# A change to a kernel

A Trainium2 kernel in Tile. Each change is traced through the code before it is run; then its result is given, and at the end why.

## The inputs

From the reference program:

~~~python
D_MODEL = 1024
BATCH = 1
SEQ = 1024
DEPTH = 2
N_MIXERS = 2
EXPAND = 2
D_INNER = EXPAND * D_MODEL
RMS_EPS = 1e-6
GLA_HEADS = 4
GLA_DK = D_MODEL // 2
GLA_DV = D_INNER
GLA_HEAD_K = GLA_DK // GLA_HEADS
GLA_HEAD_V = GLA_DV // GLA_HEADS
GLA_GATE_RANK = 16
GLA_GATE_NORMALIZER = 16.0
GLA_CHUNK = 64
GLA_PROJ = 2 * GLA_DK + 2 * GLA_DV + GLA_GATE_RANK
SSD_HEAD_DIM = 64
SSD_HEADS = D_INNER // SSD_HEAD_DIM
SSD_GROUPS = 8
SSD_HEADS_PER_GROUP = SSD_HEADS // SSD_GROUPS
SSD_STATE = 128
SSD_CONV = 4
SSD_CHUNK = 64
SSD_CONV_DIM = D_INNER + 2 * SSD_GROUPS * SSD_STATE
SSD_PROJ = D_INNER + SSD_CONV_DIM + SSD_HEADS
N_GLA = (DEPTH + 1) // 2
N_SSD = DEPTH // 2
kernel_name = "hybrid_gla_mamba2_interleaved"
_drawn_inputs = setup_inputs
def setup_inputs(seed: int = 0) -> dict:
    key = jax.random.key(seed)
    ks = jax.random.split(key, 17)
    f32 = jnp.float32
    def normal(k, shape, scale):
        return jax.random.normal(k, shape, f32) * scale
    x = jax.random.normal(ks[0], (BATCH, SEQ, D_MODEL), f32)
    norm_w = 1.0 + normal(ks[1], (DEPTH, D_MODEL), 0.02)
    gla_in_proj = normal(ks[2], (N_GLA, D_MODEL, GLA_PROJ), D_MODEL ** -0.5)
    gla_gate_up = normal(ks[3], (N_GLA, GLA_GATE_RANK, GLA_DK), GLA_GATE_RANK ** -0.5)
    gla_gate_bias = normal(ks[4], (N_GLA, GLA_DK), 0.1)
    gla_head_norm = 1.0 + normal(ks[5], (N_GLA, GLA_HEAD_V), 0.02)
    gla_out_proj = normal(ks[6], (N_GLA, GLA_DV, D_MODEL), GLA_DV ** -0.5)
    ssd_in_proj = normal(ks[7], (N_SSD, D_MODEL, SSD_PROJ), D_MODEL ** -0.5)
    ssd_conv_w = normal(ks[8], (N_SSD, SSD_CONV, SSD_CONV_DIM), SSD_CONV ** -0.5)
    ssd_conv_b = normal(ks[9], (N_SSD, SSD_CONV_DIM), 0.02)
    dt0 = jnp.exp(jax.random.uniform(ks[10], (N_SSD, SSD_HEADS), f32, np.log(1e-3), np.log(1e-1)))
    ssd_dt_bias = dt0 + jnp.log(-jnp.expm1(-dt0))
    ssd_a_log = jnp.log(jax.random.uniform(ks[11], (N_SSD, SSD_HEADS), f32, 1.0, 16.0))
    ssd_d = 1.0 + normal(ks[12], (N_SSD, SSD_HEADS), 0.02)
    ssd_gate_norm = 1.0 + normal(ks[13], (N_SSD, D_INNER), 0.02)
    ssd_out_proj = normal(ks[14], (N_SSD, D_INNER, D_MODEL), D_INNER ** -0.5)
    final_norm = 1.0 + normal(ks[15], (D_MODEL,), 0.02)
    return {"x": x, "norm_w": norm_w,
            "gla_in_proj": gla_in_proj, "gla_gate_up": gla_gate_up, "gla_gate_bias": gla_gate_bias,
            "gla_head_norm": gla_head_norm, "gla_out_proj": gla_out_proj,
            "ssd_in_proj": ssd_in_proj, "ssd_conv_w": ssd_conv_w, "ssd_conv_b": ssd_conv_b,
            "ssd_dt_bias": ssd_dt_bias, "ssd_a_log": ssd_a_log, "ssd_d": ssd_d,
            "ssd_gate_norm": ssd_gate_norm, "ssd_out_proj": ssd_out_proj,
            "final_norm": final_norm}
def setup_inputs(seed=0):
    import zlib
    import numpy as np
    out = dict(_drawn_inputs(seed))
    spreads = {}
    factors = {'gla_head_norm': 4.342,
     'ssd_conv_b': 2.975,
     'ssd_d': 7.284,
     'ssd_gate_norm': 4.284,
     'final_norm': 2.861}
    for name, (base, spread) in spreads.items():
        noise = np.random.default_rng([zlib.crc32(name.encode()), seed]).standard_normal(out[name].shape)
        drawn = base * np.exp(spread * noise) if base else spread * noise
        out[name] = __import__('jax').numpy.asarray(drawn.astype(out[name].dtype))
    for name, factor in factors.items():
        out[name] = (out[name] * factor).astype(out[name].dtype)
    return out
~~~

## The kernel

This version passes the check below.

~~~python
from contextlib import ExitStack
import numpy as np
import concourse.bass as bass
import concourse.tile as tile
from concourse import mybir
from concourse._compat import with_exitstack
from concourse.masks import make_identity
F32 = mybir.dt.float32
F32R = mybir.dt.float32r
U8 = mybir.dt.uint8
AF = mybir.ActivationFunctionType
ALU = mybir.AluOpType
P = 128
T = 512
NT = 2
D = 1024
KB = D // P
NC = T // P
EPS = 1e-6
NTMP = 8
LN_EXP = "natural_log_exp_and_others"
GH = 4
DI = 2048
LEVELS = (32, 16, 8, 4, 2, 1)
SG = 8
C_NORM = 0
C_FIN = C_NORM + 16
C_GB = C_FIN + 8
C_HN = C_GB + 4
C_CW = C_HN + 4
C_CB = C_CW + 128
C_GN = C_CB + 32
C_DS = C_GN + 16
C_DTB = C_DS + 16
C_AL = C_DTB + 1
N_PAR = C_AL + 1
@with_exitstack
def hybrid_kernel(ctx: ExitStack, tc: tile.TileContext, xT, w_in0, w_gk, w_up, w_out0,
                  w_in1, w_dt, w_out1, par, masks, tri, out):
    nc = tc.nc
    V, A, G, PE = nc.vector, nc.scalar, nc.gpsimd, nc.tensor
    dma = nc.sync.dma_start
    def pool(name, bufs, **k):
        return ctx.enter_context(tc.tile_pool(name=name, bufs=bufs, **k))
    cst = pool("cst", 1)
    sb = pool("sb", 1)
    psp = pool("psp", 4, space=bass.MemoryType.PSUM)
    psm = pool("psm", 4, space=bass.MemoryType.PSUM)
    dram = pool("dram", 1, space=bass.MemoryType.DRAM)
    cnt = [0]
    def tl(tag, bufs, shape=(P, T), dt=F32):
        cnt[0] += 1
        return sb.tile(list(shape), dt, name=f"{tag}_{cnt[0]}", tag=tag, bufs=bufs)
    def ps(tag):
        cnt[0] += 1
        return (psp if tag == "pp" else psm).tile([P, T], F32, name=f"{tag}_{cnt[0]}", tag=tag)
    def tmp(n=P):
        t = tl("t", NTMP)
        return t[:] if n == P else t[0:n, :]
    def c3(ap, w=P):
        return ap.rearrange("p (n w) -> p n w", w=w)
    pr = cst.tile([P, N_PAR], F32, name="pr")
    dma(pr[:], par)
    ident = cst.tile([P, P], F32, name="ident")
    make_identity(nc, ident)
    ones = cst.tile([P, P], F32, name="ones")
    G.memset(ones[:], 1.0)
    one = ones[:, 0:1]
    msk = cst.tile([P, len(LEVELS) + 1, 64], U8, name="msk")
    trim = cst.tile([P, P], F32, name="trim")
    idd = cst.tile([64, 32], F32, name="idd")
    idr = cst.tile([64, 32], F32R, name="idr")
    onr = cst.tile([P, P], F32R, name="onr")
    V.tensor_copy(onr[:], ones[:])
    ea_log = cst.tile([32, 1], F32, name="ea_log")
    halo = cst.tile([P, 32, 3], F32, name="halo")
    a64 = cst.tile([P, NC, 64], F32, name="a64")
    at = cst.tile([P, NC, P], F32, name="at")
    def late_constants():
        mskf = tmp()
        dma(mskf[:, 0:7 * 64], masks)
        dma(trim[:], tri)
        G.memset(a64[:], 0.0)
        G.memset(at[:], 0.0)
        V.tensor_copy(msk[:].rearrange("p s w -> p (s w)"), mskf[:, 0:7 * 64])
        V.tensor_tensor(idd[:], ident[0:64, 0:32], ident[0:64, 32:64], op=ALU.add)
        V.tensor_copy(idr[:], idd[:])
        A.activation(ea_log[:], pr[0:32, C_AL:C_AL + 1], AF.Exp)
    def col(c, n=P):
        return pr[0:n, c:c + 1]
    x1 = [[dram.tile([P, T], F32, name=f"x1_{k}_{t}") for t in range(NT)] for k in range(KB)]
    S_carry = [dram.tile([P, T], F32, name=f"S_{h}") for h in range(GH)]
    a_cum = [dram.tile([32, T], F32, name=f"a_cum_{t}") for t in range(NT)]
    H_carry = [dram.tile([P, 256], F32, name=f"H_{g}") for g in range(SG)]
    def xsrc(layer, k, t):
        return x1[k][t][:] if layer else xT[k, :, t * T:(t + 1) * T]
    RAWS, SPLIT = 3, 4
    units = []
    raws, parts = {}, {}
    pend = []
    pos = [0]
    END = object()
    def prefetch(i):
        for n in range(len(parts), min(len(raws), i + SPLIT)):
            w, prep = units[n][1], units[n][3:]
            hi = tl("wh", 5, dt=F32R)
            lo = tl("wl", 5, dt=F32R)
            A.copy(hi[:, 0:w], raws[n][:, 0:w])
            G.tensor_tensor(lo[:, 0:w], raws[n][:, 0:w], hi[:, 0:w].bitcast(F32), op=ALU.subtract)
            parts[n] = prep[0](hi, lo) if prep else (hi, lo)
        for n in range(len(raws), min(len(units), len(parts) + RAWS)):
            src, w = units[n][:2]
            raws[n] = tl("wraw", RAWS)
            dma(raws[n][:, 0:w], src)
    def flush():
        while pend:
            pend.pop(0)()
    def run(n, sides):
        for _ in range(n):
            i = pos[0]
            prefetch(i)
            after = list(pend)
            pend.clear()
            units[i][2](*parts[i])
            for f in after:
                f()
            pos[0] += 1
            for s in list(sides):
                s[2] += s[1]
                while s[2] >= 1 and s in sides:
                    s[2] -= 1
                    if next(s[0], END) is END:
                        sides.remove(s)
    def drain(g):
        for _ in g:
            pass
    def mm3(o, lh, ll, rh, rl, first, last):
        PE.matmul(o, lh, rh, start=first, stop=False)
        PE.matmul(o, lh, rl, start=False, stop=False)
        PE.matmul(o, ll, rh, start=False, stop=last)
    def rows_units(src, rh, rl, evac):
        box = []
        def half(hf):
            def f(wh, wl):
                if hf == 0:
                    box.append(ps("pp"))
                for k in range(4):
                    ks = slice(k * P, (k + 1) * P)
                    mm3(box[0][:], wh[:, ks], wl[:, ks], rh[4 * hf + k], rl[4 * hf + k],
                        hf == 0 and k == 0, hf == 1 and k == 3)
                if hf == 1:
                    pend.append(lambda: evac(box[0]))
            return f
        for hf in range(2):
            units.append((src[:, hf * T:(hf + 1) * T], T, half(hf)))
    def small_unit(src, m, rh, rl, evac):
        def prep(wh, wl):
            w2 = tl("w2", 1, (P, KB, 64), F32R)
            for i, w in enumerate((wh, wl)):
                V.tensor_copy(w2[:, :, i * m:(i + 1) * m], c3(w[:, 0:KB * m].bitcast(F32), m))
            return (w2,)
        def f(w2):
            o = ps("pp")
            for k in range(KB):
                PE.matmul(o[0:2 * m, :], w2[:, k, 0:2 * m], rh[k], start=(k == 0), stop=False)
                PE.matmul(o[0:2 * m, :], w2[:, k, 0:2 * m], rl[k], start=False, stop=(k == KB - 1))
            pend.append(lambda: evac(o))
        units.append((src, KB * m, f, prep))
    def rstd_steps(ssum, n, box):
        hi, lo = tl("t", NTMP, dt=F32R)[:], tl("t", NTMP, dt=F32R)[:]
        A.copy(hi, ssum)
        V.tensor_tensor(lo, ssum, hi.bitcast(F32), op=ALU.subtract)
        p = ps("mb")
        PE.matmul(p[:], onr[:], hi, start=True, stop=False)
        PE.matmul(p[:], onr[:], lo, start=False, stop=True)
        yield
        v, l = tmp(), tmp()
        V.tensor_scalar(v, p[:], 1.0 / n, EPS, op0=ALU.mult, op1=ALU.add)
        A.activation(l, v, AF.Ln)
        A.activation(l, l, AF.Exp, scale=-0.5)
        r = tl("rstd", 2)[:]
        V.tensor_tensor(v, v, l, op=ALU.mult)
        V.scalar_tensor_tensor(v, v, -0.5, l, op0=ALU.mult, op1=ALU.mult)
        V.scalar_tensor_tensor(r, v, 1.5, l, op0=ALU.add, op1=ALU.mult)
        box.append(r)
        yield
    def square_into(ss, src, first, eng):
        if first:
            A.activation(ss, src, AF.Square)
        else:
            sq = tmp()
            A.activation(sq, src, AF.Square)
            eng.tensor_tensor(ss, ss, sq, op=ALU.add)
    def loader(layer, t):
        tiles = []
        if layer == 0 and t == 0:
            return lambda k: accs[k]
        def get(k):
            while len(tiles) < min(KB, k + 3):
                tiles.append(tl("xn", 3))
                dma(tiles[-1][:], xsrc(layer, len(tiles) - 1, t))
            return tiles[k][:]
        return get
    def norm_stats(layer, t, box):
        get = loader(layer, t)
        get(0)
        ss = tl("ss", 3)[:]
        for k in range(KB):
            x = get(k)
            square_into(ss, x, k == 0, V)
            yield
        yield from rstd_steps(ss, D, box)
    def norm_apply(layer, t, box, rh, rl):
        get = loader(layer, t)
        get(0)
        r = box[0]
        for k in range(KB):
            x = get(k)
            h = tmp()
            V.scalar_tensor_tensor(h, x, col(C_NORM + layer * KB + k), r, op0=ALU.mult, op1=ALU.mult)
            a = tl(f"hh{k}", 1, dt=F32R)[:]
            b = tl(f"hl{k}", 1, dt=F32R)[:]
            A.copy(a, h)
            V.tensor_tensor(b, h, a.bitcast(F32), op=ALU.subtract)
            rh.append(a)
            rl.append(b)
            if k % 2:
                yield
    accs = {}
    def load_acc(t):
        for k in range(KB):
            accs[k] = tl(f"acc{k}", 1)[:]
            dma(accs[k], xsrc(0, k, t))
            if t:
                yield
    class Gla:
        def __init__(self, t):
            self.t = t
            self.rh, self.rl = [], []
            self.q, self.k, self.v, self.g, self.y = {}, {}, {}, {}, {}
        def gk(self):
            def evac(o):
                low = tmp(32)
                A.copy(low, o[0:32, :])
                st = tl("stp", 2, (96, T), F32R)
                V.tensor_copy(st[0:32, :], low)
                V.tensor_tensor(st[32:64, :], low, st[0:32, :].bitcast(F32), op=ALU.subtract)
                V.tensor_copy(st[64:96, :], low)
                self.low = st[:]
            small_unit(w_gk, 16, self.rh, self.rl, evac)
        def qkv(self, h):
            base = h * 10
            rh, rl = self.rh, self.rl
            def eq(o):
                self.q[h] = tl("m0", 2)[:]
                A.mul(self.q[h], o[:], 128.0 ** -0.5)
            def ek(o):
                self.k[h] = tl("m1", 2)[:]
                A.copy(self.k[h], o[:])
            rows_units(w_in0[base], rh, rl, eq)
            rows_units(w_in0[base + 1], rh, rl, ek)
            banks = []
            def vrow(kb):
                def f(wh, wl):
                    if kb == 0:
                        banks.extend(ps("pp") for _ in range(NC))
                    for c in range(NC):
                        cs = slice(c * P, (c + 1) * P)
                        o = banks[c][:]
                        PE.matmul(o, rh[kb][:, cs], wh[:], start=(kb == 0), stop=False)
                        PE.matmul(o, rh[kb][:, cs], wl[:], start=False, stop=False)
                        PE.matmul(o, rl[kb][:, cs], wh[:], start=False, stop=(kb == KB - 1))
                    if kb == KB - 1:
                        def evac():
                            self.v[h] = []
                            for c in range(NC):
                                vt = tl("v", 6)[:]
                                if c % 2:
                                    V.tensor_copy(vt, banks[c][:])
                                else:
                                    A.copy(vt, banks[c][:])
                                self.v[h].append(vt)
                        pend.append(evac)
                return f
            for kb in range(KB):
                units.append((w_in0[base + 2 + kb // 2][:, (kb % 2) * T:(kb % 2 + 1) * T], T, vrow(kb)))
        def gate(self, h):
            self.g[h] = []
            def eg(o):
                g = tl("sg", 4)[:]
                A.copy(g, o[:])
                self.g[h].append(g)
            for vb in range(4):
                rows_units(w_in0[h * 10 + 6 + vb], self.rh, self.rl, eg)
        def outp(self, h):
            t = self.t
            def unit(fb):
                def f(wh, wl):
                    yh, yl = self.y[h]
                    o = ps("pp")
                    for k in range(4):
                        ks = slice(k * P, (k + 1) * P)
                        mm3(o[:], wh[:, ks], wl[:, ks], yh[k], yl[k], k == 0, k == 3)
                    def evac():
                        V.tensor_tensor(accs[fb], o[:], accs[fb], op=ALU.add)
                        if h == GH - 1:
                            pend.append(lambda: dma(x1[fb][t][:], accs[fb]))
                    pend.append(evac)
                return f
            for fb in range(KB):
                i = (h // 2) * KB + fb
                units.append((w_out0[i][:, (h % 2) * T:(h % 2 + 1) * T], T, unit(fb)))
        def mixer(self, h):
            t = self.t
            q, k = self.q[h], self.k[h]
            wraw = tl("wupr", 1, (96, P))
            dma(wraw[:], w_up[:, h * P:(h + 1) * P])
            wup = tl("wup", 2, (96, P), F32R)
            V.tensor_copy(wup[:], wraw[:])
            V.tensor_tensor(wup[64:96, :], wraw[64:96, :], wup[64:96, :].bitcast(F32), op=ALU.subtract)
            S = None
            if t:
                S = tl("x", 4)[:]
                dma(S, S_carry[h][:])
            yield
            z = ps("mb")
            PE.matmul(z[:], wup[:], self.low, start=True, stop=True)
            yield
            m, l = tmp(), tmp()
            A.activation(l, z[:], AF.Abs, bias=col(C_GB + h))
            V.tensor_scalar(m, z[:], col(C_GB + h), 0.0, op0=ALU.add, op1=ALU.min)
            A.activation(l, l, AF.Exp, scale=-1.0)
            A.activation(l, l, AF.Ln, bias=one)
            b = tl("m2", 1)[:]
            for c in range(NC):
                cs = slice(c * P, (c + 1) * P)
                V.tensor_tensor_scan(b[:, cs], m[:, cs], l[:, cs], 0.0, op0=ALU.add, op1=ALU.subtract)
            yield
            bc = c3(b)
            dec = tl("decg", 2, (P, NC))
            A.activation(dec[:].unsqueeze(2), bc[:, :, P - 1:P], AF.Exp, scale=1.0 / 16)
            kd = tmp()
            V.tensor_tensor(c3(kd), bc[:, :, P - 1:P].to_broadcast([P, NC, P]), bc, op=ALU.subtract)
            A.activation(kd, kd, AF.Exp, scale=1.0 / 16)
            V.tensor_tensor(kd, k, kd, op=ALU.mult)
            yield
            qd = tl("x", 4)[:]
            A.activation(qd, b, AF.Exp, scale=1.0 / 16)
            V.tensor_tensor(qd, q, qd, op=ALU.mult)
            def level(s):
                w = 2 * s
                bv = c3(b, w)
                d = tmp()
                dv = c3(d, w)
                V.tensor_tensor(dv, bv, bv[:, :, s - 1:s].to_broadcast([P, T // w, w]), op=ALU.subtract)
                A.activation(dv[:, :, 0:s], dv[:, :, 0:s], AF.Exp, scale=-1.0 / 16)
                A.activation(dv[:, :, s:w], dv[:, :, s:w], AF.Exp, scale=1.0 / 16)
                V.tensor_tensor(dv[:, :, 0:s], c3(k, w)[:, :, 0:s], dv[:, :, 0:s], op=ALU.mult)
                V.tensor_tensor(dv[:, :, s:w], c3(q, w)[:, :, s:w], dv[:, :, s:w], op=ALU.mult)
                return d
            lv64 = level(64)
            yield
            ptk = ps("mb")
            for c in range(NC):
                cs = slice(c * P, (c + 1) * P)
                PE.transpose(ptk[:, cs], kd[:, cs], ident[:])
            p64 = ps("mb")
            for c in range(NC):
                PE.matmul(p64[0:64, c * 64:(c + 1) * 64], lv64[:, c * P:c * P + 64],
                          lv64[:, c * P + 64:(c + 1) * P], start=True, stop=True)
            lev = [level(LEVELS[0])]
            yield
            ktok = tl("ktok", 1)[:]
            A.copy(ktok, ptk[:])
            A.copy(at[0:64, :, 64:P], c3(p64[0:64, 0:NC * 64], 64))
            lev.append(level(LEVELS[1]))
            yield
            sets = list(LEVELS) + [0]
            for i in range(0, len(sets), 2):
                pg = ps("mb")
                two = sets[i:i + 2]
                for slot, s in enumerate(two):
                    lt, rt = (lev[i + slot],) * 2 if s else (k, q)
                    for c in range(NC):
                        for hh in range(2):
                            cs = slice(c * P + hh * 64, c * P + hh * 64 + 64)
                            PE.matmul(pg[hh * 64:hh * 64 + 64, slot * 256 + c * 64:slot * 256 + (c + 1) * 64],
                                      lt[:, cs], rt[:, cs], start=True, stop=True)
                for s in sets[i + 2:i + 4]:
                    if s:
                        lev.append(level(s))
                yield
                for slot in range(len(two)):
                    V.copy_predicated(
                        a64[:], msk[:, i + slot, :].unsqueeze(1).to_broadcast([P, NC, 64]),
                        c3(pg[:, slot * 256:(slot + 1) * 256], 64))
                if i + 2 < len(sets):
                    yield
            A.copy(at[0:64, :, 0:64], a64[0:64, :, :])
            A.copy(at[64:P, :, 64:P], a64[64:P, :, :])
            yield
            v = self.v[h]
            o = tl("o", 1, (P, 2, NC, 256))
            o = o[:].rearrange("p a c w -> p (a c w)").rearrange("p (b w) -> p b w", b=4)
            nst = NC - 1 if t == NT - 1 else NC
            def state(c):
                if c < nst:
                    p = ps("mb")
                    PE.matmul(p[:], ktok[:, c * P:(c + 1) * P], v[c], start=True, stop=True)
                    return p
            pst = state(0)
            yield
            for c in range(NC):
                cs = slice(c * P, (c + 1) * P)
                po = ps("mb")
                for vb in range(4):
                    vs = slice(vb * P, (vb + 1) * P)
                    if S is not None:
                        PE.matmul(po[:, vs], S[:, vs], qd[:, cs], start=True, stop=False)
                    PE.matmul(po[:, vs], v[c][:, vs], at[:, c, :], start=(S is None), stop=True)
                if c < nst:
                    Sn = tl("x", 4)[:]
                    if S is None:
                        V.tensor_copy(Sn, pst[:])
                    else:
                        V.scalar_tensor_tensor(Sn, S, dec[:, c:c + 1], pst[:], op0=ALU.mult, op1=ALU.add)
                    S = Sn
                    if c == NC - 1:
                        dma(S_carry[h][:], S)
                pst = state(c + 1)
                yield
                A.copy(o[:, :, cs], c3(po[:]))
            yield
            ss = tl("ss", 3)[:]
            for vb in range(4):
                square_into(ss, o[:, vb, :], vb == 0, G)
                if vb % 2:
                    yield
            yield
            box = []
            yield from rstd_steps(ss, 512, box)
            for g in self.g[h]:
                A.activation(g, g, AF.Silu)
            A.preload_act_table_set(LN_EXP)
            yh, yl = [], []
            self.y[h] = yh, yl
            for vb in range(4):
                u = tmp()
                V.scalar_tensor_tensor(u, o[:, vb, :], col(C_HN + vb), box[0], op0=ALU.mult, op1=ALU.mult)
                G.tensor_tensor(u, u, self.g[h][vb], op=ALU.mult)
                yield
                a = tl("yh", 6, dt=F32R)[:]
                c = tl("yl", 6, dt=F32R)[:]
                A.copy(a, u)
                V.tensor_tensor(c, u, a.bitcast(F32), op=ALU.subtract)
                yh.append(a)
                yl.append(c)
    class Ssd:
        def __init__(self, t):
            self.t = t
            self.rh, self.rl = [], []
            self.b, self.c, self.x, self.z, self.y, self.r = {}, {}, {}, {}, {}, []
        def dt(self):
            def evac(o):
                self.s1 = tmp(64)
                A.copy(self.s1, o[0:64, :])
            small_unit(w_dt, 32, self.rh, self.rl, evac)
        def steps(self):
            self.gss = tl("ss", 3)[:]
            yield
            yield
            px = ps("mb")
            PE.matmul(px[0:32, :], idd[:], self.s1, start=True, stop=True)
            yield
            bias = col(C_DTB, 32)
            m, e, u, l = (tmp(32) for _ in range(4))
            A.activation(e, px[0:32, :], AF.Abs, bias=bias)
            V.tensor_scalar(m, px[0:32, :], bias, 0.0, op0=ALU.add, op1=ALU.max)
            A.activation(e, e, AF.Exp, scale=-1.0)
            yield
            V.tensor_scalar(u, e, 1.0, None, op0=ALU.add)
            A.activation(l, u, AF.Ln)
            V.scalar_tensor_tensor(u, u, -1.0, e, op0=ALU.add, op1=ALU.subtract)
            A.activation(e, l, AF.Exp, scale=-1.0)
            yield
            V.tensor_tensor(u, u, e, op=ALU.mult)
            V.tensor_tensor(l, l, u, op=ALU.subtract)
            dt = m
            V.tensor_tensor(dt, l, m, op=ALU.add)
            ac, wd = e, u
            V.tensor_scalar(l, dt, ea_log[:], -1.0, op0=ALU.mult, op1=ALU.mult)
            for c in range(NC):
                cs = slice(c * P, (c + 1) * P)
                V.tensor_tensor_scan(ac[:, cs], ones[0:32, 0:1].to_broadcast([32, P]), l[:, cs], 0.0,
                                     op0=ALU.mult, op1=ALU.add)
            dma(a_cum[self.t][:], ac)
            acs = tl("stp", 2, (96, T), F32R)[0:64, :]
            self.acs = acs
            V.tensor_copy(acs[0:32, :], ac)
            V.tensor_tensor(acs[32:64, :], ac, acs[0:32, :].bitcast(F32), op=ALU.subtract)
            V.tensor_tensor(c3(wd), c3(ac)[:, :, P - 1:P].to_broadcast([32, NC, P]), c3(ac), op=ALU.subtract)
            A.activation(wd, wd, AF.Exp)
            yield
            V.tensor_tensor(wd, wd, dt, op=ALU.mult)
            ex = tl("dcx", 1, (64, 32, NC), F32R)
            V.tensor_tensor(ex[:], idd[:].unsqueeze(2).to_broadcast([64, 32, NC]),
                            c3(acs.bitcast(F32))[:, :, P - 1].unsqueeze(1).to_broadcast([64, 32, NC]),
                            op=ALU.mult)
            yield
            pt = ps("mb")
            for c in range(NC):
                cs = slice(c * P, (c + 1) * P)
                for j, src in enumerate((ac, dt, wd)):
                    o = (c * 3 + j) * 32
                    PE.transpose(pt[:, o:o + 32], src[:, cs], ident[0:32, 0:32])
            pd = ps("mb")
            PE.matmul(pd[:, 0:32 * NC], onr[0:64, :], ex[:].rearrange("p h c -> p (h c)"), start=True, stop=True)
            yield
            tok = tl("tok", 2, (P, NC, 3, 32))
            V.tensor_copy(tok[:].rearrange("p c j h -> p (c j h)"), pt[:, 0:NC * 96])
            self.tok = tok
            self.dec = tl("dec", 2, (P, 32, NC))
            A.activation(self.dec[:].rearrange("p h c -> p (h c)"), pd[:, 0:32 * NC], AF.Exp)
        def conv(self, si, o, dst):
            t = self.t
            raw = tl("raw", 2, (P, T + 3))
            if t == 0:
                G.memset(raw[:, 0:3], 0.0)
            else:
                G.tensor_copy(raw[:, 0:3], halo[:, si, :])
            A.copy(raw[:, 3:], o[:])
            A.activation(dst, o[:], AF.Identity, bias=col(C_CB + si), scale=col(C_CW + 3 * 32 + si))
            for j in range(3):
                V.scalar_tensor_tensor(dst, raw[:, j:j + T], col(C_CW + j * 32 + si), dst,
                                       op0=ALU.mult, op1=ALU.add)
            if t == 0:
                G.tensor_copy(halo[:, si, :], raw[:, T:T + 3])
        def group(self, g, n0=0, n1=6):
            rh, rl = self.rh, self.rl
            if n0 == 0:
                self.x[g], self.z[g] = [], []
            def eb(o):
                self.b[g] = tl("m0", 2)[:]
                self.conv(16 + g, o, self.b[g])
            def ec(o):
                self.c[g] = tl("m1", 2)[:]
                self.conv(24 + g, o, self.c[g])
            def ex(o):
                x = tl("x", 4)[:]
                self.conv(2 * g + len(self.x[g]), o, x)
                self.x[g].append(x)
            def ez(o):
                z = tl("sg", 4)[:]
                A.copy(z, o[:])
                self.z[g].append(z)
            for i in range(n0, n1):
                rows_units(w_in1[g * 6 + i], rh, rl, (eb, ec, ex, ex, ez, ez)[i])
        def outp(self, j, fbs=range(KB)):
            t = self.t
            def unit(fb):
                def f(wh, wl):
                    o = ps("pp")
                    for k in range(4):
                        ks = slice(k * P, (k + 1) * P)
                        yh, yl = self.y[4 * j + k]
                        mm3(o[:], wh[:, ks], wl[:, ks], yh, yl, k == 0, k == 3)
                    if j == 3:
                        x = tl("xn", 3)
                        dma(x[:], xsrc(1, fb, t))
                    def evac():
                        if j == 0:
                            accs[fb] = tl(f"acc{fb}", 1)[:]
                            A.copy(accs[fb], o[:])
                            return
                        a = accs[fb]
                        V.tensor_tensor(a, o[:], a, op=ALU.add)
                        if j < 3:
                            return
                        V.tensor_tensor(a, a, self.r[0], op=ALU.mult)
                        V.tensor_tensor(a, a, x[:], op=ALU.add)
                        if fb == 0:
                            self.fss = tl("ss", 3)[:]
                        square_into(self.fss, a, fb == 0, V)
                    pend.append(evac)
                return f
            for fb in fbs:
                i = (j // 2) * KB + fb
                units.append((w_out1[i][:, (j % 2) * T:(j % 2 + 1) * T], T, unit(fb)))
        def mixer(self, g):
            t, tok, dec = self.t, self.tok, self.dec
            Bt, Ct, X, Z = self.b[g], self.c[g], self.x[g], self.z[g]
            H = [None]
            if t:
                H[0] = tl("Hw", 4, (P, 256))[:]
                dma(H[0], H_carry[g][:])
            def bcast(i):
                CD = [tl("v", 6)[:] for _ in range(2)]
                for hh in range(2):
                    h = 4 * g + 2 * i + hh
                    dma(CD[hh], a_cum[t][h:h + 1, :].to_broadcast([P, T]))
                return CD
            def decays(i, CD):
                M = []
                for hh in range(2):
                    h = 4 * g + 2 * i + hh
                    m = tl("v", 6)[:]
                    for c in range(NC):
                        cs = slice(c * P, (c + 1) * P)
                        V.tensor_scalar(m[:, cs], CD[hh][:, cs], tok[:, c, 0, h:h + 1], 0.0,
                                        op0=ALU.subtract, op1=ALU.min)
                    A.activation(CD[hh], CD[hh], AF.Exp)
                    M.append(m)
                return M
            def exps(M, CD):
                for hh in range(2):
                    A.activation(M[hh], M[hh], AF.Exp)
                    G.tensor_tensor(CD[hh], Ct, CD[hh], op=ALU.mult)
            def outputs(i, M, CD):
                py = ps("mb")
                for c in range(NC):
                    cs = slice(c * P, (c + 1) * P)
                    for part in range(2):
                        for hh in range(2):
                            fs = slice((2 * i + hh) * 64, (2 * i + hh + 1) * 64)
                            o = py[hh * 64:(hh + 1) * 64, cs]
                            if part == 0:
                                if H[c] is not None:
                                    PE.matmul(o, H[c][:, fs], CD[hh][:, cs], start=True, stop=False)
                            else:
                                PE.matmul(o, xdt[:, c, fs], M[hh][:, cs], start=(H[c] is None), stop=True)
                return py
            def gated(i, py):
                kb = 2 * g + i
                y = tmp()
                V.scalar_tensor_tensor(y, X[i], col(C_DS + kb), py[:], op0=ALU.mult, op1=ALU.add)
                G.tensor_tensor(y, y, Z[i], op=ALU.mult)
                return y
            def operand(i, y):
                kb = 2 * g + i
                a = tl("yh", 6, dt=F32R)[:]
                b = tl("yl", 6, dt=F32R)[:]
                A.mul(a, y, col(C_GN + kb))
                V.scalar_tensor_tensor(b, y, col(C_GN + kb), a.bitcast(F32), op0=ALU.mult, op1=ALU.subtract)
                square_into(self.gss, y, kb == 0, G)
                self.y[kb] = (a, b)
            CD = bcast(0)
            for s in (Bt, Ct, *X):
                A.activation(s, s, AF.Silu)
            yield
            for s in Z:
                A.activation(s, s, AF.Silu)
            A.preload_act_table_set(LN_EXP)
            yield
            pcb, pb = ps("mb"), ps("mb")
            for c in range(NC):
                cs = slice(c * P, (c + 1) * P)
                PE.matmul(pcb[:, cs], Bt[:, cs], Ct[:, cs], start=True, stop=True)
            for c in range(NC):
                cs = slice(c * P, (c + 1) * P)
                PE.transpose(pb[:, cs], Bt[:, cs], ident[:])
            M = decays(0, CD)
            yield
            px = [ps("mb") for _ in range(2)]
            for i in range(2):
                for c in range(NC):
                    cs = slice(c * P, (c + 1) * P)
                    PE.transpose(px[i][:, cs], X[i][:, cs], ident[:])
            cbm = tl("m2", 1)[:]
            V.tensor_tensor(c3(cbm), c3(pcb[:]), trim[:].unsqueeze(1).to_broadcast([P, NC, P]), op=ALU.mult)
            btok = tl("ktok", 1)[:]
            A.copy(btok, pb[:])
            exps(M, CD)
            yield
            xx = tl("o", 1, (P, 2, NC, 256))
            xdt, xde = xx[:, 0], xx[:, 1]
            for dst, j in ((xde, 2), (xdt, 1)):
                for i in range(2):
                    h0 = 4 * g + 2 * i
                    V.tensor_tensor(dst[:, :, i * P:(i + 1) * P].rearrange("p c (h f) -> p c h f", h=2),
                                    px[i][:].rearrange("p (c h f) -> p c h f", c=NC, h=2),
                                    tok[:, :, j, h0:h0 + 2].unsqueeze(3).to_broadcast([P, NC, 2, 64]), op=ALU.mult)
            yield
            nst = NC - 1 if t == NT - 1 else NC
            pst = [ps("mb") for _ in range(2)]
            for c in range(nst):
                PE.matmul(pst[c // 2][:, (c % 2) * 256:(c % 2 + 1) * 256], btok[:, c * P:(c + 1) * P], xde[:, c, :],
                          start=True, stop=True)
            for hh in range(2):
                V.tensor_tensor(M[hh], M[hh], cbm, op=ALU.mult)
            yield
            CD1 = bcast(1)
            for c in range(nst):
                s = pst[c // 2][:, (c % 2) * 256:(c % 2 + 1) * 256]
                Hn = tl("Hw", 4, (P, 256))[:]
                if H[c] is None:
                    V.tensor_copy(Hn, s)
                else:
                    V.tensor_tensor(c3(Hn, 64), c3(H[c], 64),
                                    dec[:, 4 * g:4 * g + 4, c:c + 1].to_broadcast([P, 4, 64]), op=ALU.mult)
                    V.tensor_tensor(Hn, Hn, s, op=ALU.add)
                H.append(Hn)
                if c == NC - 1:
                    dma(H_carry[g][:], Hn)
            yield
            py0 = outputs(0, M, CD)
            CD = CD1
            M = decays(1, CD)
            yield
            exps(M, CD)
            y0 = gated(0, py0)
            yield
            operand(0, y0)
            for hh in range(2):
                V.tensor_tensor(M[hh], M[hh], cbm, op=ALU.mult)
            yield
            py1 = outputs(1, M, CD)
            yield
            y1 = gated(1, py1)
            yield
            operand(1, y1)
            if g == SG - 1:
                yield
                yield
                yield from rstd_steps(self.gss, DI, self.r)
        def final(self):
            box = []
            yield from rstd_steps(self.fss, D, box)
            for fb in range(KB):
                a = accs[fb]
                V.scalar_tensor_tensor(a, a, col(C_FIN + fb), box[0], op0=ALU.mult, op1=ALU.mult)
                dma(out[fb, :, self.t * T:(self.t + 1) * T], a)
                yield
    ph = [Gla(0), Gla(1), Ssd(0), Ssd(1)]
    seq = []
    def block(side, *fs):
        n0 = len(units)
        for f in fs:
            f()
        seq.append((len(units) - n0, side))
    def first(p):
        if p < 2:
            return lambda: ph[p].gk(), lambda: ph[p].qkv(0)
        return lambda: ph[p].dt(), lambda: ph[p].group(0)
    box = [[] for _ in ph]
    class Lazy:
        def __init__(self, f):
            self.f, self.g = f, None
        def __iter__(self):
            return self
        def __next__(self):
            if self.g is None:
                self.g = self.f()
            return next(self.g)
    def stats(p):
        return Lazy(lambda: norm_stats(p // 2, p % 2, box[p]))
    def apply(p):
        return Lazy(lambda: norm_apply(p // 2, p % 2, box[p], ph[p].rh, ph[p].rl))
    def mixq(g, h, rate):
        return [[Lazy(lambda: g.mixer(h)), rate, 0.0]]
    block([], *first(0))
    for p in range(2):
        g = ph[p]
        for h in range(GH):
            o = [lambda: g.outp(h - 1)] if h else ([lambda: ph[0].outp(3)] if p else [])
            mix = mixq(g, h, 1.5 if h == p == 0 else 1.1)
            if h < GH - 1:
                if h == 0 and p:
                    block(mix, lambda: g.gate(h), *o)
                    block([[load_acc(1), 1.0, 0.0]], lambda: g.qkv(h + 1))
                else:
                    if h == GH - 2:
                        mix.append([stats(p + 1), 0.5, 0.0])
                    block(mix, lambda: g.gate(h), *o, lambda: g.qkv(h + 1))
            else:
                block(mix, lambda: g.gate(h))
                block([[apply(p + 1), 0.6, 0.0]], *o)
                if p == 0:
                    block([], *first(1))
                else:
                    block([[Lazy(ph[2].steps), 0.8, 0.0]], lambda: ph[2].dt(), lambda: ph[2].group(0, 0, 2))
                    block([], lambda: ph[2].group(0, 2, 6))
    for p in range(2, 4):
        s = ph[p]
        for g in range(SG):
            nxt = [lambda: s.group(g + 1)] if g < SG - 1 else []
            side = mixq(s, g, 1.1)
            if p == 2 and g == SG - 2:
                side.append([stats(3), 1.0, 0.0])
            if p == 3 and g == 1:
                side.append([Lazy(ph[2].final), 1.0, 0.0])
            if g == 0:
                block(side, *nxt, lambda: ph[p - 1].outp(3))
            elif g == SG - 1:
                if p == 2:
                    side.append([apply(3), 0.6, 0.0])
                    block(side, lambda: s.outp(2))
                    block([[Lazy(ph[3].steps), 0.8, 0.0]], *first(3))
                else:
                    block(side, lambda: s.outp(2))
                    block(None, lambda: s.outp(3))
            elif g in (2, 4):
                block(side, *nxt, lambda: s.outp(g // 2 - 1, range(4)))
            elif g in (3, 5):
                block(side, lambda: s.outp(g // 2 - 1, range(4, 8)), *nxt)
            else:
                block(side, *nxt)
    A.preload_act_table_set(LN_EXP)
    drain(load_acc(0))
    drain(stats(0))
    prefetch(-SPLIT)
    prefetch(0)
    drain(apply(0))
    late_constants()
    active = []
    for n, side in seq:
        if side is None:
            for a in active:
                drain(a[0])
            active.clear()
        else:
            active.extend(side)
        run(n, active)
    for a in active:
        drain(a[0])
    flush()
    drain(ph[3].final())
def _cols(v):
    return np.ascontiguousarray(v.reshape(-1, P).T)
def _slab(w):
    n = w.shape[0] // P
    return w.reshape(n, P, w.shape[1]).transpose(1, 0, 2).reshape(P, -1)
def _layout(i):
    f = {k: np.asarray(v) for k, v in i.items()}
    a = {}
    a["xT"] = f["x"][0].T.reshape(KB, P, 1024)
    w = f["gla_in_proj"][0]
    s = []
    for h in range(GH):
        s.append(_slab(w[:, h * P:(h + 1) * P]))
        s.append(_slab(w[:, 512 + h * P:512 + (h + 1) * P]))
        v0 = 1024 + h * 512
        for j in range(4):
            s.append(_slab(w[j * 256:(j + 1) * 256, v0:v0 + 512]))
        for j in range(4):
            c = 3072 + h * 512 + j * P
            s.append(_slab(w[:, c:c + P]))
    a["w_in0"] = np.stack(s)
    a["w_gk"] = _slab(w[:, 5120:5136])
    u = f["gla_gate_up"][0]
    a["w_up"] = np.concatenate([u] * 6, 0)
    def outw(wo):
        return np.stack([_slab(wo[kg * 1024:(kg + 1) * 1024, fb * P:(fb + 1) * P])
                         for kg in range(2) for fb in range(KB)])
    a["w_out0"] = outw(f["gla_out_proj"][0])
    w = f["ssd_in_proj"][0]
    s = []
    for g in range(SG):
        cols = [2048 + 2048 + g * P, 2048 + 3072 + g * P, 2048 + 2 * g * P, 2048 + (2 * g + 1) * P,
                2 * g * P, (2 * g + 1) * P]
        s += [_slab(w[:, c:c + P]) for c in cols]
    a["w_in1"] = np.stack(s)
    a["w_dt"] = _slab(w[:, 6144:6176])
    a["w_out1"] = outw(f["ssd_out_proj"][0])
    par = np.zeros((P, N_PAR), np.float32)
    par[:, C_NORM:C_NORM + 16] = _cols(f["norm_w"])
    par[:, C_FIN:C_FIN + 8] = _cols(f["final_norm"])
    par[:, C_GB:C_GB + 4] = _cols(f["gla_gate_bias"][0])
    par[:, C_HN:C_HN + 4] = _cols(f["gla_head_norm"][0])
    par[:, C_CW:C_CW + 128] = _cols(f["ssd_conv_w"][0])
    par[:, C_CB:C_CB + 32] = _cols(f["ssd_conv_b"][0])
    par[:, C_GN:C_GN + 16] = _cols(f["ssd_gate_norm"][0])
    par[:, C_DS:C_DS + 16] = _cols(np.repeat(f["ssd_d"][0], 64))
    par[0:32, C_DTB] = f["ssd_dt_bias"][0]
    par[0:32, C_AL] = f["ssd_a_log"][0]
    a["par"] = par
    j = np.arange(64)[:, None]
    c = np.arange(64)[None, :]
    m = [((j // (2 * s)) == (c // (2 * s))) & (j % (2 * s) < s) & (c % (2 * s) >= s) for s in LEVELS] + [j == c]
    m = np.stack(m, 1).astype(np.float32)
    a["masks"] = np.concatenate([m, m], 0)
    a["tri"] = (np.arange(P)[None, :] >= np.arange(P)[:, None]).astype(np.float32)
    return {k: np.ascontiguousarray(v) for k, v in a.items()}
_ORDER = ["xT", "w_in0", "w_gk", "w_up", "w_out0", "w_in1", "w_dt", "w_out1", "par", "masks", "tri"]
def kernel(**inputs):
    import concourse.bacc as bacc
    from concourse.bass_utils import run_bass_kernel_spmd
    arrays = _layout(inputs)
    nc = bacc.Bacc("TRN2", target_bir_lowering=False, num_devices=1)
    args = [nc.dram_tensor(n, arrays[n].shape, mybir.dt.from_np(arrays[n].dtype), kind="ExternalInput").ap()
            for n in _ORDER]
    out = nc.dram_tensor("out", (KB, P, 1024), F32, kind="ExternalOutput").ap()
    with tile.TileContext(nc, schedule_with_timeline_sim=True) as tc:
        hybrid_kernel(tc, *args, out)
    r = run_bass_kernel_spmd(nc, [arrays], core_ids=[0])
    return np.ascontiguousarray(r.results[0]["out"].reshape(1024, 1024).T).reshape(1, 1024, 1024)
~~~

## The check

Each version is built for the chip and then run in the instruction-level simulator with its race detector on. The run must end, and the outputs must be finite and agree with the reference within bounds. A version can fail by a data race, a semaphore race, a deadlock, NaN or inf, wrong values, a read of memory that it has not written, or a refusal by the build. The simulator fills memory that was never written with NaN and refuses most reads of bytes that still belong to an earlier tile. Tile gives a tile its slot at its first write; tiles of one tag take their slots in the order in which the code first writes them, while other ready work may be reordered; a deadlock over slots is found when the kernel is built.

## Change 1, to the kernel above

~~~diff
--- before.py
+++ after.py
@@ -151,8 +151,7 @@
                 if hf == 1:
                     pend.append(lambda: evac(box[0]))
             return f
-        for hf in range(2):
-            units.append((src[:, hf * T:(hf + 1) * T], T, half(hf)))
+        return [(src[:, hf * T:(hf + 1) * T], T, half(hf)) for hf in range(2)]
     def small_unit(src, m, rh, rl, evac):
         def prep(wh, wl):
             w2 = tl("w2", 1, (P, KB, 64), F32R)
@@ -193,8 +192,6 @@
             eng.tensor_tensor(ss, ss, sq, op=ALU.add)
     def loader(layer, t):
         tiles = []
-        if layer == 0 and t == 0:
-            return lambda k: accs[k]
         def get(k):
             while len(tiles) < min(KB, k + 3):
                 tiles.append(tl("xn", 3))
@@ -227,21 +224,45 @@
             if k % 2:
                 yield
     accs = {}
+    def raw_rows(rh, rl, r):
+        ss = tl("ss", 3)[:]
+        for k in range(KB):
+            x = accs[k]
+            w = col(C_NORM + k)
+            a = tl(f"hh{k}", 1, dt=F32R)[:]
+            b = tl(f"hl{k}", 1, dt=F32R)[:]
+            A.mul(a, x, w)
+            V.scalar_tensor_tensor(b, x, w, a.bitcast(F32), op0=ALU.mult, op1=ALU.subtract)
+            rh.append(a)
+            rl.append(b)
+            square_into(ss, x, k == 0, V)
+            yield
+        yield from rstd_steps(ss, D, r)
+        p = ps("mb")
+        for c in range(NC):
+            PE.transpose(p[:, c * P:(c + 1) * P], r[0][:, c * P:(c + 1) * P], ident[:])
+        rt = cst.tile([P, NC], F32, name="rtok")
+        V.tensor_copy(rt[:].unsqueeze(2), c3(p[:])[:, :, 0:1])
+        r.append(rt[:])
     def load_acc(t):
         for k in range(KB):
             accs[k] = tl(f"acc{k}", 1)[:]
             dma(accs[k], xsrc(0, k, t))
-            if t:
-                yield
+            yield
     class Gla:
         def __init__(self, t):
-            self.t = t
+            self.t, self.raw, self.r = t, t == 0, []
             self.rh, self.rl = [], []
             self.q, self.k, self.v, self.g, self.y = {}, {}, {}, {}, {}
+        def plain(self, dst, o):
+            if self.raw:
+                V.tensor_tensor(dst, o, self.r[0][0:dst.shape[0], :], op=ALU.mult)
+            else:
+                A.copy(dst, o)
         def gk(self):
             def evac(o):
                 low = tmp(32)
-                A.copy(low, o[0:32, :])
+                self.plain(low, o[0:32, :])
                 st = tl("stp", 2, (96, T), F32R)
                 V.tensor_copy(st[0:32, :], low)
                 V.tensor_tensor(st[32:64, :], low, st[0:32, :].bitcast(F32), op=ALU.subtract)
@@ -253,12 +274,17 @@
             rh, rl = self.rh, self.rl
             def eq(o):
                 self.q[h] = tl("m0", 2)[:]
-                A.mul(self.q[h], o[:], 128.0 ** -0.5)
+                if self.raw:
+                    V.scalar_tensor_tensor(self.q[h], o[:], 128.0 ** -0.5, self.r[0], op0=ALU.mult, op1=ALU.mult)
+                else:
+                    A.mul(self.q[h], o[:], 128.0 ** -0.5)
             def ek(o):
                 self.k[h] = tl("m1", 2)[:]
-                A.copy(self.k[h], o[:])
-            rows_units(w_in0[base], rh, rl, eq)
-            rows_units(w_in0[base + 1], rh, rl, ek)
+                self.plain(self.k[h], o[:])
+            uq, uk = rows_units(w_in0[base], rh, rl, eq), rows_units(w_in0[base + 1], rh, rl, ek)
+            units.extend([uq[0], uk[0], uq[1], uk[1]] if self.raw and h == 0 else uq + uk)
+            if self.raw and h == 0:
+                self.gk()
             banks = []
             def vrow(kb):
                 def f(wh, wl):
@@ -275,7 +301,9 @@
                             self.v[h] = []
                             for c in range(NC):
                                 vt = tl("v", 6)[:]
-                                if c % 2:
+                                if self.raw:
+                                    A.mul(vt, banks[c][:], self.r[1][:, c:c + 1])
+                                elif c % 2:
                                     V.tensor_copy(vt, banks[c][:])
                                 else:
                                     A.copy(vt, banks[c][:])
@@ -288,10 +316,10 @@
             self.g[h] = []
             def eg(o):
                 g = tl("sg", 4)[:]
-                A.copy(g, o[:])
+                self.plain(g, o[:])
                 self.g[h].append(g)
             for vb in range(4):
-                rows_units(w_in0[h * 10 + 6 + vb], self.rh, self.rl, eg)
+                units.extend(rows_units(w_in0[h * 10 + 6 + vb], self.rh, self.rl, eg))
         def outp(self, h):
             t = self.t
             def unit(fb):
@@ -554,7 +582,7 @@
                 A.copy(z, o[:])
                 self.z[g].append(z)
             for i in range(n0, n1):
-                rows_units(w_in1[g * 6 + i], rh, rl, (eb, ec, ex, ex, ez, ez)[i])
+                units.extend(rows_units(w_in1[g * 6 + i], rh, rl, (eb, ec, ex, ex, ez, ez)[i]))
         def outp(self, j, fbs=range(KB)):
             t = self.t
             def unit(fb):
@@ -738,8 +766,10 @@
             f()
         seq.append((len(units) - n0, side))
     def first(p):
-        if p < 2:
-            return lambda: ph[p].gk(), lambda: ph[p].qkv(0)
+        if p == 0:
+            return (lambda: ph[0].qkv(0),)
+        if p == 1:
+            return lambda: ph[1].gk(), lambda: ph[1].qkv(0)
         return lambda: ph[p].dt(), lambda: ph[p].group(0)
     box = [[] for _ in ph]
     class Lazy:
@@ -757,7 +787,7 @@
         return Lazy(lambda: norm_apply(p // 2, p % 2, box[p], ph[p].rh, ph[p].rl))
     def mixq(g, h, rate):
         return [[Lazy(lambda: g.mixer(h)), rate, 0.0]]
-    block([], *first(0))
+    block([[Lazy(lambda: rows), 1.0, 0.0]], *first(0))
     for p in range(2):
         g = ph[p]
         for h in range(GH):
@@ -805,11 +835,11 @@
             else:
                 block(side, *nxt)
     A.preload_act_table_set(LN_EXP)
-    drain(load_acc(0))
-    drain(stats(0))
-    prefetch(-SPLIT)
-    prefetch(0)
-    drain(apply(0))
+    xs, rows = load_acc(0), raw_rows(ph[0].rh, ph[0].rl, ph[0].r)
+    for k in range(KB):
+        next(xs)
+        next(rows)
+        prefetch(k // 2 - SPLIT + 1)
     late_constants()
     active = []
     for n, side in seq:
~~~

### Trace

1. Hunks, in order.
   - `rows_units` returns a list, and its callers extend `units`.
   - `loader` loses its layer 0, t=0 case.
   - `raw_rows` writes `hh`/`hl` without rstd, then `ss`, one `rstd` tile (tag bufs 2), one `mb` bank and a new `cst` tile `rtok` [P,4].
   - `load_acc` always yields.
   - `Gla` gains `raw` and `r`. `plain`, `eq` and the v evacuation multiply by `r[0]` or `r[1]` for t=0.
   - Unit order for h=0 becomes q0, k0, q1, k1, gk, then v.
   - `eg` uses `plain`.
   - `first(0)` is `qkv(0)` alone, with `rows` as side work.
   - The prologue interleaves `xs`, `rows` and `prefetch`.

2. Are all units still registered? Q and k go through `units.extend`, the gates through `units.extend(rows_units(...))`, and Ssd likewise. `self.gk()` appends one unit at index 4. Block 0 has 4+1+8 = 13 units, as before.

3. Prologue. k=0 calls prefetch(-3): raws 0..2 load and no part is made. k=1: part 0, raw 3. k=2: part 1, raw 4. k=4: part 2, raw 5. k=6: part 3, raw 6. Four parts fit the 5 `wh` slots, and three raws outstanding fit RAWS = 3. `accs[k]` is written by `next(xs)` before `next(rows)` reads it. The eight calls end at the yield of k=7.

4. Is `r[0]` present before the first evacuation? Unit 0's side step issues the rstd matmuls, unit 1's appends `r[0]`, and unit 2's makes `rtok`. The q evacuation is queued by unit 2 and runs in unit 3. The k evacuation runs in unit 4, gk's in unit 5, and v's comes later. The order holds.

5. Values. `h` was x·w·r. The raw form puts x·w in the matmuls and multiplies each token column by r afterwards, which is linear. `onr` makes every partition of r equal, so the transpose of each 128 columns gives r[token] in column 0. `c3(p[:])[:, :, 0:1]` is [P,4,1], matching `rt[:].unsqueeze(2)`. For v the partition is the token, so the scale `[:, c:c+1]` is right. VectorE takes one PSUM input in `plain` and the other from SBUF, and ScalarE reads PSUM with a [P,1] scale. Both are legal: the Trainium skill's PSUM page limits VectorE to one PSUM tensor input.

6. Space. The `sb` tags add to 202808 bytes: t 16384, wh+wl 20480, wraw 6144, w2 2048, hh+hl 32768, acc 16384, xn 6144, ss 6144, rstd 4096, stp 4096, m0/m1/m2 10240, v 12288, sg 8192, x 8192, ktok 2048, o 8192, yh+yl 24576, wupr/wup 1536, decg 32, raw 4120, dcx 512, tok 3072, dec 1024, Hw 4096. `cst` adds 7116, giving 209924 against about 212,800. `rtok` adds 16 bytes before padding, so it fits.

7. PSUM `pp` at vrow(0): q, k and gk hold three slots and the four banks follow. The last bank needs gk's slot, freed by an evacuation that needs only `r[0]`, `t` and `stp`. None of these depends on vrow, so this closes.

8. How long does `r[0]` live? It was never held across heads before. Now it is read by every `eq`, `ek` and `eg` of t=0, the last being the fourth `eg` of `gate(3)`. Its tag is `r = tl("rstd", 2)`, so one of two slots is occupied from block 0 to the end of gate(3). Do the other `rstd` tiles fit through the single remaining slot? Slots come from a free pool, so a long holder alone is harmless. Mixer(0)'s tile is released before mixer(1)'s is written, and heads 0 and 1 pass.

9. Block h=2: `mix` holds mixer(2) at 1.1 and `stats(1)` at 0.5. The units are gate(2) 8, outp(1) 8 and qkv(3) 4+8, so 28.
   - `norm_stats` yields eight times, then once after the rstd matmul. Its `r` is written in call 10, after unit 20.
   - Mixer yields: 7 up to the second level, 7 in the sets loop (2+2+2+1), 1 for `at`, 1 for state(0), 4 over c, 1, then 2 for squares, 1, then 1 in rstd. That is 25, and `r` is written in call 26. floor(1.1·24) = 26, so it comes after unit 24.
   - Mixer(1) got 30 calls in its own 28 units, and its last `box[0]` read is in call 30 at the latest. Its slot is therefore released.

   The code order of `rstd` first writes is raw r, mixer(0), mixer(1), stats(1), mixer(2).

10. When mixer(2)'s `r` is to be written, one slot belongs to raw r, whose last readers are gate(3)'s evacuations. The other belongs to stats(1), whose `box[1]` is read by `apply(1)`, queued only after gate(3). Can either be released without mixer(2)?
    - Raw r: `eg` of gate(3) writes `g = tl("sg", 4)`. All four `sg` slots hold `self.g[2]`, released only after `G.tensor_tensor(u, u, self.g[h][vb], ...)` in mixer(2). That follows `V.scalar_tensor_tensor(u, ..., box[0], ...)` with mixer(2)'s own `r`. The path closes on itself.
    - stats(1): `norm_apply` writes `h = tmp()` under tag `t`. Those first writes come in code after mixer(2)'s `u = tmp()` tiles, and the `u` tiles need the blocked `r`. First writes of one tag keep code order, so reordering ready work cannot get past this.

11. Did the former code have this? There, t=0 kept no rstd across heads: its r was read only by `apply(0)` in the prologue. Stats(1) and mixer(2) filled two slots, and mixer(2) released its own before mixer(3). The third holder is new.

12. Later hunks. Ssd and Gla(1) take the old paths with `raw` false. `load_acc(1)` yields as it did.

13. Weighing. Arithmetic, operands, prologue and space hold. The slot cycle is fixed by tag counts and code order on every schedule: mixer(2)'s rstd waits on raw r, raw r on gate(3)'s `eg`, `eg` on `sg`, and `sg` on mixer(2). The forecast is a deadlock over slots found at build.

Verdict before the run: it deadlocks (chance of passing: 5 in 100).

### Result

The version deadlocked.

~~~text
DeadlockException: Deadlock detected!
Tile raw_1534_7085 (needed by I-7086, InstMemset from kernel.py::556) is waiting for a slot of tag 'raw' of pool 'sb' (bufs=2); all of that tag's slots are held by raw_1504_6961, raw_1522_7028.
Tile acc0_917_4288 (needed by I-4289, InstDMACopy from kernel.py::250) is waiting for a slot of tag 'acc0' of pool 'sb' (bufs=1); all of that tag's slots are held by acc0_1_119.
Tile acc1_923_4321 (needed by I-4322, InstDMACopy from kernel.py::250) is waiting for a slot of tag 'acc1' of pool 'sb' (bufs=1); all of that tag's slots are held by acc1_8_133.
Tile acc2_930_4354 (needed by I-4355, InstDMACopy from kernel.py::250) is waiting for a slot of tag 'acc2' of pool 'sb' (bufs=1); all of that tag's slots are held by acc2_15_148.
Tile acc3_936_4380 (needed by I-4381, InstDMACopy from kernel.py::250) is waiting for a slot of tag 'acc3' of pool 'sb' (bufs=1); all of that tag's slots are held by acc3_22_163.
Tile acc4_947_4412 (needed by I-4413, InstDMACopy from kernel.py::250) is waiting for a slot of tag 'acc4' of pool 'sb' (bufs=1); all of that tag's slots are held by acc4_26_172.
Tile acc5_951_4432 (needed by I-4433, InstDMACopy from kernel.py::250) is waiting for a slot of tag 'acc5' of pool 'sb' (bufs=1); all of that tag's slots are held by acc5_33_187.
Tile acc6_958_4459 (needed by I-4460, InstDMACopy from kernel.py::250) is waiting for a slot of tag 'acc6' of pool 'sb' (bufs=1); all of that tag's slots are held by acc6_37_196.
Tile acc7_965_4488 (needed by I-4489, InstDMACopy from kernel.py::250) is waiting for a slot of tag 'acc7' of pool 'sb' (bufs=1); all of that tag's slots are held by acc7_44_211.
Tile xn_675_3179 (needed by I-3180, InstDMACopy from kernel.py::198) is waiting for a slot of tag 'xn' of pool 'sb' (bufs=3); all of that tag's slots are held by xn_669_3167, xn_670_3169, xn_671_3171.
[cut]
~~~

## Trying a fix

Step 10 found this: mixer(2)'s `rstd`, raw `r[0]`, gate(3)'s `sg` and mixer(2) close a ring. The list is cut before any `rstd` line. `xn_675_3179`, waiting on 669, 670 and 671, is likely `norm_apply` stuck behind tag `t`; `acc0_917_4288` and `raw_1534_7085` are later waits. The long-lived `r[0]` needs a slot outside `rstd`.

~~~diff
--- before.py
+++ after.py
@@ -166,5 +166,5 @@
             pend.append(lambda: evac(o))
         units.append((src, KB * m, f, prep))
-    def rstd_steps(ssum, n, box):
+    def rstd_steps(ssum, n, box, tag="rstd", w=T):
         hi, lo = tl("t", NTMP, dt=F32R)[:], tl("t", NTMP, dt=F32R)[:]
         A.copy(hi, ssum)
@@ -178,5 +178,5 @@
         A.activation(l, v, AF.Ln)
         A.activation(l, l, AF.Exp, scale=-0.5)
-        r = tl("rstd", 2)[:]
+        r = tl(tag, 2, (P, w))[:, 0:T]
         V.tensor_tensor(v, v, l, op=ALU.mult)
         V.scalar_tensor_tensor(v, v, -0.5, l, op0=ALU.mult, op1=ALU.mult)
@@ -238,5 +238,5 @@
             square_into(ss, x, k == 0, V)
             yield
-        yield from rstd_steps(ss, D, r)
+        yield from rstd_steps(ss, D, r, "raw", T + 3)
         p = ps("mb")
         for c in range(NC):
~~~

Tag `raw` has two slots that only `conv` of Ssd uses, so `r[0]` sits there at no extra space and is released after gate(3)'s evacuations, which need nothing from Ssd. Stats(1) and mixer(2) again share the two `rstd` slots as in the passing kernel. The shape equals `conv`'s, so the slot size is unchanged. What remains is a second fault in the new start-up code that the deadlock hid; the orders and values traced there hold, so a pass is expected. Chance of passing: 90 in 100.

The patched version passed the check.

The patched version passed, which bears out the cause; it was not run on a chip. The patch cures the slot cycle by letting `r[0]` outlive the heads in tag `raw`, adding no bytes, giving up no part of the change and adding no wait against Ssd's later `raw` tiles that the code shows as binding. The printed numbers fit the reading of the `xn` tile as `norm_apply`'s: between tiles 671 and 675 lie three numbers, which that code gives to `h`, `hh0` and `hl0` before it asks for the fourth `xn` tile. That `h` waits on tag `t` is read from the code, not from a printed line. The pass shows that the deadlock needed `r[0]` in tag `rstd`; the path of the ring through `sg` is read from the code, since no `rstd` or `sg` line is printed.

## Why change 1 failed

The rule is the settled slot rule: tiles of one tag are first written in code order, and a slot frees only after its tile's last access, here its last reader. Before the change, two `rstd` slots sufficed because the t=0 scale was already inside `hh` and `hl`, so no evacuation read it and it was free before the first mixer.

On a chip. The build stops while the instructions are being ordered, so no program exists and nothing reaches a chip.

The trace in hindsight. The forecast was right, by the cause that the repair confirms. Steps 8 to 10 decided it. Step 9's counts recount: mixer(2)'s `r` falls in call 26, reached after unit 24 at rate 1.1; `stats(1)` writes its own in call 10, after unit 20 at rate 0.5.

Step 1 is false in "one `mb` bank": `raw_rows` takes two `mb` tiles, one inside `rstd_steps` and one for the transposes. Nothing later rests on that.

The space sum recounts to 202808 + 7116 = 209924; with `rtok` it is 209940 of about 212,800 before padding, and the patched version adds nothing to it. Its pass settles, for the check, the values, the PSUM slots of step 7 and the space.

To carry over. When a scale factor is moved from before a matmul to its evacuations, follow the factor's tile to its last reader and count every other tile of its tag written in that span, with the slots those last readers themselves need.
